# A change to a kernel

A Trainium2 kernel in Tile for eight cores. Each change is traced through the code before it is run; then its result is given, and at the end why.

## The inputs

From the reference program:

~~~python
D_MODEL = 1024
BATCH = 1
SEQ = 1024
DEPTH = 1
PLE_DIM = 256
D_MIX = D_MODEL
GDN_HEADS = 4
GDN_DK = 128
GDN_DV = 128
GDN_QK_W = GDN_HEADS * GDN_DK
GDN_V_W = GDN_HEADS * GDN_DV
GDN_CONV = 4
GDN_CHUNK = 64
CONF_CH = D_MIX - GDN_V_W
CONF_WIDTH = 31
N_GROUPS = 8
EXPERTS_PER_GROUP = 8
N_EXPERTS = N_GROUPS * EXPERTS_PER_GROUP
TOP_K = 2
D_EXPERT = 256
MOE_BLOCK = 128
EPS = 1e-6
IN_COLS = 2 * GDN_QK_W + 2 * GDN_V_W + 2 * GDN_HEADS + 2 * CONF_CH
kernel_name = 'hybrid_gdn_conformer_hmoe_block'
_drawn_inputs = setup_float32
def setup_float32(seed: int = 0) -> dict:
    key = jax.random.key(0)
    ks = jax.random.split(key, 24)
    f32 = jnp.float32
    def nrm(k, shape, scale):
        return jax.random.normal(k, shape, f32) * scale
    def gain(k, shape):
        return 1.0 + 0.05 * jax.random.normal(k, shape, f32)
    dt = jnp.exp(jax.random.uniform(ks[5], (DEPTH, GDN_HEADS), f32, np.log(1e-3), np.log(1e-1)))
    return {
        'x': nrm(ks[0], (BATCH, SEQ, D_MODEL), 1.0),
        'p': nrm(ks[1], (DEPTH, BATCH, SEQ, PLE_DIM), 1.0),
        'g_mix': gain(ks[2], (DEPTH, D_MODEL)),
        'w_in': nrm(ks[3], (DEPTH, D_MODEL, IN_COLS), D_MODEL ** -0.5),
        'w_conv_qkv': nrm(ks[4], (DEPTH, GDN_CONV, 2 * GDN_QK_W + GDN_V_W), GDN_CONV ** -0.5),
        'a_log': jnp.log(jax.random.uniform(ks[6], (DEPTH, GDN_HEADS), f32, 1.0, 16.0)),
        'dt_bias': dt + jnp.log(-jnp.expm1(-dt)),
        'g_gdn_out': gain(ks[7], (DEPTH, GDN_DV)),
        'b_glu': nrm(ks[8], (DEPTH, 2 * CONF_CH), 0.02),
        'w_conv_dw': nrm(ks[9], (DEPTH, CONF_WIDTH, CONF_CH), CONF_WIDTH ** -0.5),
        'b_conv_dw': nrm(ks[10], (DEPTH, CONF_CH), 0.02),
        'ln_conv_g': gain(ks[11], (DEPTH, CONF_CH)),
        'ln_conv_b': nrm(ks[12], (DEPTH, CONF_CH), 0.02),
        'w_out': nrm(ks[13], (DEPTH, D_MIX, D_MODEL), D_MIX ** -0.5),
        'g_moe': gain(ks[14], (DEPTH, D_MODEL)),
        'w_group_router': nrm(ks[15], (DEPTH, D_MODEL, N_GROUPS), D_MODEL ** -0.5),
        'w_expert_router': nrm(ks[16], (DEPTH, D_MODEL, N_EXPERTS), D_MODEL ** -0.5),
        'w_up': nrm(ks[17], (DEPTH, N_EXPERTS, D_MODEL, 2 * D_EXPERT), D_MODEL ** -0.5),
        'w_down': nrm(ks[18], (DEPTH, N_EXPERTS, D_EXPERT, D_MODEL), D_EXPERT ** -0.5),
        'g_ple': gain(ks[19], (DEPTH, D_MODEL)),
        'w_ple_gate': nrm(ks[20], (DEPTH, D_MODEL, D_MODEL), D_MODEL ** -0.5),
        'w_ple_proj': nrm(ks[21], (DEPTH, PLE_DIM, D_MODEL), PLE_DIM ** -0.5),
        'g_final': gain(ks[22], (D_MODEL,)),
    }
def setup_float32(seed=0):
    import zlib
    import numpy as np
    out = dict(_drawn_inputs(seed))
    spreads = {}
    factors = {'b_glu': 3.714, 'ln_conv_b': 4.496, 'g_ple': 6.908}
    for name, (base, spread) in spreads.items():
        noise = np.random.default_rng([zlib.crc32(name.encode()), seed]).standard_normal(out[name].shape)
        drawn = base * np.exp(spread * noise) if base else spread * noise
        out[name] = __import__('jax').numpy.asarray(drawn.astype(out[name].dtype))
    for name, factor in factors.items():
        out[name] = (out[name] * factor).astype(out[name].dtype)
    return out
def setup_inputs():
    return {k: jnp.asarray(v).astype(jnp.bfloat16) for k, v in setup_float32(0).items()}
~~~

## The kernel

This version passes the check below. Parts that the changes do not touch are left out, as marked.

~~~python
import math
import concourse.bass as bass
from concourse import mybir
from concourse.masks import make_identity
from concourse.libnrt import PhysicalAddress, get_dma_mask_from_physical, logical_to_physical_core_id
A = mybir.AluOpType
F = mybir.ActivationFunctionType
X = mybir.AxisListType
f32 = mybir.dt.float32
bf = mybir.dt.bfloat16
u32 = mybir.dt.uint32
ALL = [list(range(8))]
EPS = 1e-6
CAP = 16
def input_shard_spec():
    h4 = ("core_a", "core_b")
    return {
        "w_conv_dw": (None, None, h4),
        "b_conv_dw": (None, h4),
    }
def kernel(tc, ins, outs):
    nc = tc.nc
    out = outs[0]
    V, S, G, T = nc.vector, nc.scalar, nc.gpsimd, nc.tensor
# ... lines 25 to 34 left out
    with P0c as P0, PSc as PS:
        def ps(tag="ps"):
            return PS.tile([128, 512], f32, name=tag, tag=tag, bufs=5 if tag == "ps" else 3)
        def psb(tag="ps"):
            return PS.tile([128, 1024], bf, name=tag + "b", tag=tag, bufs=5 if tag == "ps" else 3)
        def a2a(o, i, pat="R P S F -> S P R F", rep=False):
            with tc.collective(replica_groups=ALL, shared_outs=[o], sems=1) as cc:
                (recv,) = cc.sems
                if rep:
                    inc = cc.remote_dma_broadcast_einops(o, i, remote_sem=recv, repeat=pat)
                else:
                    inc = cc.remote_dma_broadcast_einops(o, i, remote_sem=recv, rearrange=pat)
                cc.wait_inc(recv, inc, acquire=[o])
        t = lambda n, s, d=bf: P0.tile(s, d, name=n)
        wpp = t("wpp", [128, 2, 1024])
# ... lines 50 to 54 left out
        mixc = t("mixc", [128, 8, 64])
        mixg = t("mixg", [128, 8, 64])
        ident = t("ident", [128, 128])
        vT = t("vT", [128, 24], f32)
# ... lines 59 to 65 left out
        mhalf = t("mhalf", [128, 8], f32)
        phalf = t("phalf", [128, 8], f32)
        ones = t("ones", [128, 128])
# ... lines 69 to 71 left out
        P1 = P1c.__enter__()
        q1 = lambda n, s, d=bf: P1.tile(s, d, name=n)
        f2 = lambda n: P1.tile([128, 512], f32, name=n, tag="f2", bufs=4)
        PEc = tc.sbuf_pool(name="pe", bufs=1, side="right")
        PE_ = PEc.__enter__()
        qe = lambda n, s, d=bf: PE_.tile(s, d, name=n)
        wo = q1("wo", [128, 8, 1024])
        xm = PE_.tile([128, 4, 1024], bf, name="xm", tag="xmdw")
        xh = qe("xh", [32, 1024])
        wi = qe("wi", [128, 6, 8, 128])
# ... lines 82 to 92 left out
        cols = [512, 0, 1024, 2056, 2568, 1536]
        def ldw(b):
            nc.sync.dma_start(out=wi[:, b, :, :], in_=wik[:, :, bass.ds(hd * 128 + cols[b], 128)])
        S.dma_start(out=vA[0:8, :], in_=ins["g_mix"][0].rearrange("(k p) -> k p", p=128))
        for i in range(4):
            nc.sync.dma_start(out=xm[:, i, :], in_=x[bass.ds(j * 512 + 128 * i, 128), :])
        S.dma_start(out=wba[:], in_=wik[:, :, 2048:2056])
        S.dma_start(out=al4[:], in_=ins["a_log"][:, :].broadcast_to([128, 4]))
        S.dma_start(out=dt4[:], in_=ins["dt_bias"][:, :].broadcast_to([128, 4]))
# ... lines 102 to 127 left out
        nc.sync.dma_start(out=wo[:], in_=ins["w_out"][0].rearrange("(k p) c -> p k c", p=128))
        def ldu(e):
            nc.sync.dma_start(out=wu[:, e], in_=wup[bass.ds(pid * 64 + 8 * e, 8)].rearrange("k p c -> p k c"))
        def sel(o, pat, op, base, cm, fill=0.0):
            G.affine_select(o, o, pattern=pat, compare_op=op, fill=fill, base=base, channel_multiplier=cm)
        S.preload_act_table_set("natural_log_exp_and_others")
# ... lines 134 to 143 left out
        onef = q1("onef", [128, 128], f32)
# ... lines 145 to 153 left out
        pv = psb("pf")
        T.transpose(pv[:, 0:8], vA[0:8, :], ident[0:8, 0:8])
        V.tensor_copy(gA[:, 0:8], pv[:, 0:8])
        n1 = qe("n1", [128, 8, 544])
        jk_ = lambda: P1.tile([128, 1024], bf, name="junk", tag="f2", bufs=4)
        def tr_x(src, P, c0, w):
            pt = psb()
            for k in range(8):
                T.transpose(pt[:, k * 128 : k * 128 + w], src[:, k * 128 : k * 128 + 128], ident[0:P, 0:P])
            V.tensor_tensor(
                n1[:, :, c0 : c0 + w],
                pt[:].rearrange("p (k t) -> p k t", k=8)[:, :, 0:w],
                gA[:, 0:8].unsqueeze(2).broadcast_to([128, 8, w]),
                A.mult,
            )
# ... lines 169 to 173 left out
        pba = ps("pf")
# ... lines 175 to 187 left out
        R = qe("R", [128, 544], f32)
        pR = ps("pf")
        for i in range(4):
            T.matmul(pR[:, 128 * i : 128 * i + 128], lhsT=onef[:], rhs=dR[:, i, :], start=True, stop=True)
        pRh = ps("pf")
# ... lines 193 to 217 left out
        pvq = psb("pf")
# ... lines 219 to 237 left out
        oc = q1("oc", [128, 128])
# ... lines 239 to 247 left out
        vt = q1("vt", [128, 512])
        def proj(b):
            for hf in (1, 0):
                c = slice(272 * hf, 272 * hf + 272)
                pp_ = ps("pf" if b else "ps")
                for k in range(8):
                    T.matmul(pp_[:, 0:272], lhsT=wi[:, b, k, :], rhs=n1[:, k, c], start=(k == 0), stop=(k == 7))
                V.tensor_tensor(raw[:, b, c], pp_[:, 0:272], R[:, c], A.mult)
        def conv4(b):
            pc = ps("pf" if b else "ps")
            db = [1, 0, 2][b]
            for i in range(4):
                T.matmul(pc[:], lhsT=dq[:, 3 * i + db, :], rhs=raw[:, b, 29 + i : 29 + i + 512], start=(i == 0), stop=(i == 3))
            th = f2("th")
            S.activation(th[:], pc[:], F.Tanh, scale=0.5)
            dst = vt[:] if b == 2 else kq[:, b, :]
            V.scalar_tensor_tensor(dst, th[:], 1.0, pc[:], A.add, A.mult)
# ... lines 265 to 275 left out
        S.activation(ay, ay, F.Exp, scale=-1.0)
# ... lines 277 to 280 left out
        gt = gt_[:].rearrange("p (i c) -> p i c", i=4)
        for i in range(4):
            V.tensor_scalar(gt[:, i, :], tri[:], g[:, i : i + 1], None, A.mult)
        pg = ps("pf")
# ... lines 285 to 288 left out
        eg = sc[:, 24:40]
# ... lines 290 to 295 left out
        Dm = q1("Dm", [128, 512], f32)
# ... lines 297 to 301 left out
        kT, qT = kq[:, 0, :], kq[:, 1, :]
        k2 = P1.tile([128, 512], bf, name="k2", tag="kq2")
# ... lines 304 to 307 left out
        sk, br2, sq, ngc = sc[:, 40:44], sc[:, 44:48], sc[:, 48:52], sc[:, 52:56]
# ... lines 309 to 313 left out
        LT = q1("LT", [128, 4, 128])
        qkT = q1("qkT", [128, 4, 128])
        Dm3 = Dm[:].rearrange("p (i c) -> p i c", i=4)
        Tm = q1("Tm", [128, 4, 128])
        Um = q1("Um", [128, 4, 128])
# ... lines 319 to 355 left out
        vk = q1("vk", [128, 4, 256])
        kd = q1("kd", [128, 2, 4, 128])
# ... lines 358 to 374 left out
        dg = q1("dg", [128, 8, 128])
        G.tensor_tensor(dg[:], ident[:].unsqueeze(1).broadcast_to([128, 8, 128]), eg[:, 8:16].unsqueeze(2).broadcast_to([128, 8, 128]), A.mult)
        pvb = psb("pf")
# ... lines 378 to 386 left out
        bcv, ggo, bu, bgh = vB2[:, 0:1], vB2[:, 1:2], vB2[:, 2:3], vB2[:, 3:4]
        dwu = PE_.tile([128, 4096], bf, name="dwu", tag="xmdw")
        dw2 = dwu[:, 0:2048].rearrange("p (b g c) -> p b g c", b=2, g=16)
        u2 = dwu[:, 2048:3136].rearrange("p (b t) -> p b t", b=2)
        for hf in range(2):
            G.tensor_tensor(
                dwu[:, 1024 * hf : 1024 * hf + 1024].rearrange("p (a c) -> p a c", a=16),
                sel4[:].unsqueeze(1).broadcast_to([128, 16, 64]),
                vCT[:, 16 * hf : 16 * hf + 16].unsqueeze(2).broadcast_to([128, 16, 64]),
                A.mult,
            )
        G.memset(u2[64:128, :, 543:544], 0.0)
        fz = lambda n: P1.tile([128, 512], f32, name=n, tag="fz", bufs=3)
        u = qe("u", [128, 544])
        for hf in range(2):
            c = slice(272 * hf, 272 * hf + 272)
            pgt = ps("pf")
            for k in range(8):
                T.matmul(pgt[:, 0:272], lhsT=wi[:, 4, k, :], rhs=n1[:, k, c], start=(k == 0), stop=(k == 7))
            tg = fz("tg")
            V.tensor_tensor(tg[:, 0:272], pgt[:, 0:272], R[:, c], A.mult)
            S.activation(tg[:, 0:272], tg[:, 0:272], F.Tanh, scale=0.5, bias=bgh)
            pu = ps("pf")
            for k in range(8):
                T.matmul(pu[:, 0:272], lhsT=wi[:, 3, k, :], rhs=n1[:, k, c], start=(k == 0), stop=(k == 7))
            tu = fz("tu")
            V.tensor_tensor(tu[:, 0:272], pu[:, 0:272], R[:, c], A.mult)
            V.tensor_scalar(tu[:, 0:272], tu[:, 0:272], bu, None, A.add)
            V.scalar_tensor_tensor(u[:, c], tg[:, 0:272], 1.0, tu[:, 0:272], A.add, A.mult)
        V.tensor_scalar(u[:, 0:32], u[:, 0:32], jcol[:], None, A.mult)
        for b in range(2):
            V.tensor_copy(u2[0:64, b, 2:544], u[64 * b : 64 * b + 64, 2:544])
            V.tensor_copy(u2[64:128, b, 2:543], u[64 * b : 64 * b + 64, 3:544])
        wu = t("wu", [128, 8, 8, 512])
        wd = [None]
        def ldu(e):
            nc.sync.dma_start(out=wu[:, e], in_=wup[bass.ds(pid * 64 + 8 * e, 8)].rearrange("k p c -> p k c"))
        def ldd(e):
            nc.sync.dma_start(out=wd[0][:, e], in_=wdn[bass.ds(pid * 16 + 2 * e, 2)].rearrange("k p c -> p k c"))
        def ldue(es, src):
            for e in es:
                V.tensor_copy(wu[0:1, e, 0, 0:1], src)
            for e in es:
                ldu(e)
        V.tensor_copy(gmr[0:1, 0:1], u[0:1, 543:544])
        nc.sync.dma_start(out=gmr[:], in_=ins["g_moe"][:, :].broadcast_to([128, 1024]))
        ldue([0], u[0:1, 543:544])
        cT = q1("cT", [128, 8, 64])
        pcv = ps("pf")
        for g_ in range(16):
            for b in range(2):
                T.matmul(pcv[64 * b : 64 * b + 64, :], lhsT=dw2[:, b, g_, :], rhs=u2[:, b, 2 + 2 * g_ : 514 + 2 * g_], start=(g_ == 0), stop=(g_ == 15), tile_position=(0, 64 * b))
        S.activation(cT[:].rearrange("p a b -> p (a b)"), pcv[:], F.Identity, bias=bcv, scale=0.5)
        a2a(mixc[:], cT[:])
        ldue([1, 2], mixc[0:1, 0, 0:1])
        uw = q1("uw", [128, 4, 256])
        AT = q1("AT", [128, 2, 4, 128])
        for gp in range(2):
            for i in (2 * gp, 2 * gp + 1):
                pU = ps()
                T.matmul(pU[:, 0:256], lhsT=Um[:, i, :], rhs=vk[:, i, :], start=True, stop=True)
                if i % 2:
                    S.activation(uw[:, i, :], pU[:, 0:256], F.Copy, scale=br2[:, i : i + 1])
                else:
                    V.tensor_scalar(uw[:, i, :], pU[:, 0:256], br2[:, i : i + 1], None, A.mult)
            for h in range(2):
                rr = slice(64 * h, 64 * h + 64)
                pA = ps()
                T.matmul(pA[:, 0:256], lhsT=ident[:], rhs=dg[:, 4 * h + 2 * gp : 4 * h + 2 * gp + 2, :], start=True, stop=False, skip_group_check=True)
                for m in range(2):
                    i = 2 * gp + m
                    T.matmul(pA[:, 128 * m : 128 * m + 128], lhsT=uw[:, i, 128:256], rhs=kd[:, h, i, :], start=False, stop=(m == 1), skip_group_check=True)
                if h:
                    V.tensor_copy(AT[:, h, 2 * gp : 2 * gp + 2, :].rearrange("p i c -> p (i c)"), pA[:, 0:256])
                else:
                    S.activation(AT[:, h, 2 * gp : 2 * gp + 2, :].rearrange("p i c -> p (i c)"), pA[:, 0:256], F.Copy)
        Xf = q1("Xf", [128, 9, 128])
        Xp = q1("Xp", [128, 9, 128])
        V.memset(Xp[:, 0, :], 0.0)
        V.tensor_copy(Xf[:, 0, :], ident[:])
        for n in range(8):
            i, h = n // 2, n % 2
            rr = slice(64 * h, 64 * h + 64)
            pX2 = ps()
            T.matmul(pX2[:, 0:128], lhsT=kd[:, h, i, :], rhs=uw[:, i, 0:128], start=True, stop=(n == 0))
            if n:
                T.matmul(pX2[:, 0:128], lhsT=AT[:, h, i, :], rhs=Xp[:, n, :], start=False, stop=True)
            V.tensor_copy(Xp[:, n + 1, :], pX2[:, 0:128])
            if n < 7:
                pX1 = ps()
                T.matmul(pX1[:, 0:128], lhsT=AT[:, h, i, :], rhs=Xf[:, n, :], start=True, stop=True)
                S.activation(Xf[:, n + 1, :], pX1[:, 0:128], F.Copy)
        Sall = q1("Sall", [128, 8, 128])
        ex = tc.collective(replica_groups=ALL, shared_outs=[Sall[:], mixg[:]], sems=2)
        cc = ex.__enter__()
        inc0 = cc.remote_dma_broadcast_einops(Sall[:], Xp[:, 8, :], remote_sem=cc.sems[0], repeat="R P F -> S P R F")
        cc.wait_inc(cc.sems[0], inc0, acquire=[Sall[:]])
        ldue([3], Sall[0:1, 0, 0:1])
        proj(1)
        conv4(1)
        pGq = ps()
        for i in range(4):
            T.matmul(pGq[:, 128 * i : 128 * i + 128], lhsT=kT[:, 128 * i : 128 * i + 128], rhs=qT[:, 128 * i : 128 * i + 128], start=True, stop=True)
        V.tensor_tensor(qkT[:].rearrange("p i c -> p (i c)"), pGq[:], Dm[:], A.mult)
        pE = ps("pf")
        for i in range(4):
            T.matmul(pE[:, 128 * i : 128 * i + 128], lhsT=onef[:], rhs=gt[:, i, :], start=True, stop=True)
        egb = q1("egb", [128, 512])
        S.activation(egb[:], pE[:], F.Exp)
        Qd = q1("Qd", [128, 512])
        V.tensor_tensor(Qd[:], qT, egb[:], A.mult)
        Qe = q1("Qe", [128, 512])
        pQ = ps()
        for i in range(4):
            T.matmul(pQ[:, 128 * i : 128 * i + 128], lhsT=uw[:, i, 128:256], rhs=qkT[:, i, :], start=True, stop=True)
        V.tensor_tensor(Qe[:], Qd[:], pQ[:], A.add)
        pY = ps()
        for n in range(8):
            T.matmul(pY[:, 64 * n : 64 * n + 64], lhsT=Xf[:, n, :], rhs=Qe[:, 64 * n : 64 * n + 64], start=True, stop=True)
        Yt = q1("Yt", [128, 512])
        S.activation(Yt[:], pY[:], F.Copy)
        po_ = ps()
        for i in range(4):
            T.matmul(po_[:, 128 * i : 128 * i + 128], lhsT=uw[:, i, 0:128], rhs=qkT[:, i, :], start=(i == 0), stop=False, skip_group_check=True)
        for n in range(8):
            T.matmul(po_[:, 64 * n : 64 * n + 64], lhsT=Xp[:, n, :], rhs=Qe[:, 64 * n : 64 * n + 64], start=False, stop=False, skip_group_check=True)
        zs = q1("zs", [128, 512])
        pz = ps("pf")
        for k in range(8):
            T.matmul(pz[:], lhsT=wi[:, 5, k, :], rhs=n1[:, k, 32:544], start=(k == 0), stop=(k == 7))
        zr = fz("zr")
        V.tensor_tensor(zr[:], pz[:], R[:, 32:544], A.mult)
        tz = fz("tz")
        S.activation(tz[:], zr[:], F.Tanh, scale=0.5)
        V.tensor_scalar(zr[:], zr[:], ggo, None, A.mult)
        V.scalar_tensor_tensor(zs[:], tz[:], 1.0, zr[:], A.add, A.mult)
        q2 = P1.tile([128, 512], bf, name="q2", tag="kq2")
        V.scalar_tensor_tensor(q2[:], qT, 16.0 * 128.0 * EPS, qT, A.mult, A.mult)
        c2 = P1.tile([128, 512], bf, name="c2", tag="c2yg")
        mc = mixc[:].rearrange("p a b -> p (a b)")
        V.tensor_tensor(c2[:], mc, mc, A.mult)
        pS = ps("pf")
        for h in range(4):
            T.matmul(pS[:, 0:128], lhsT=oc[:], rhs=mc[:, 128 * h : 128 * h + 128], start=(h == 0), stop=(h == 3))
        for a, src in ((0, mc), (1, c2[:])):
            for h in range(4):
                T.matmul(pS[:, 128 + a : 129 + a], lhsT=src[:, 128 * h : 128 * h + 128], rhs=oc[:, 0:1], start=(h == 0), stop=(h == 3))
        lt_ = P1.tile([128, 512], f32, name="lt", tag="fz", bufs=3)
        mu = lt_[:, 0:128]
        V.tensor_copy(lt_[:, 0:130], pS[:, 0:130])
        v1, v2 = lt_[:, 130:131], lt_[:, 131:132]
        V.tensor_tensor(v1, lt_[:, 128:129], lt_[:, 128:129], A.mult)
        V.tensor_tensor(v1, lt_[:, 129:130], v1, A.subtract)
        V.tensor_scalar(v1, v1, 0.0, EPS, A.max, A.add)
        G.tensor_tensor(v1, v1, mhalf[:, 0:1], A.pow)
        dl = lt_[:, 256:384]
        V.tensor_scalar(dl, ident[:], v1, None, A.mult)
        cnb_ = P1.tile([128, 512], f32, name="cnb", tag="fz", bufs=3)
        cnb = cnb_[:].rearrange("p (i c) -> p i c", i=4)
        pS2 = ps("pf")
        T.matmul(pS2[:, 0:128], lhsT=onef[:], rhs=dl, start=True, stop=True)
        cn_ = P1.tile([128, 512], f32, name="cn", tag="fz", bufs=3)
        cn = cn_[:].rearrange("p (i c) -> p i c", i=4)
        V.tensor_tensor(cn, mc.rearrange("p (h c) -> p h c", h=4), mu.unsqueeze(1).broadcast_to([128, 4, 128]), A.subtract)
        for h in range(4):
            V.tensor_scalar(cn[:, h, :], cn[:, h, :], vT[:, 16 + h : 17 + h], None, A.mult)
        V.tensor_tensor(cn, cn, pS2[:, 0:128].unsqueeze(1).broadcast_to([128, 4, 128]), A.mult)
        tl_ = P1.tile([128, 512], f32, name="tl", tag="f2", bufs=4)
        tl = tl_[:].rearrange("p (i c) -> p i c", i=4)
        yc = q1("yc", [128, 4, 128])
        for h in range(4):
            S.activation(tl[:, h, :], cn[:, h, :], F.Tanh, bias=vT[:, 20 + h : 21 + h])
            V.tensor_scalar(cnb[:, h, :], cn[:, h, :], vT[:, 20 + h : 21 + h], None, A.add)
        for h in range(4):
            V.scalar_tensor_tensor(yc[:, h, :], tl[:, h, :], 1.0, cnb[:, h, :], A.add, A.mult)
        tc.keep_in_program_order(S.preload_act_table_set("natural_log_exp_and_others"))
        Sin = q1("Sin", [128, 128])
        o2 = q1("o2", [128, 512])
        oz = q1("oz", [128, 512])
        fr = f2("fr")
        frb = q1("frb", [128, 512])
        yg = P1.tile([128, 8, 64], bf, name="yg", tag="c2yg")
        with tc.manual_schedule(engines={mybir.EngineType.PE}):
            pM = ps()
            T.matmul(pM[:], lhsT=ones[:], rhs=q2[:], start=True, stop=False)
            V.tensor_scalar(Sin[:], Sall[:, bass.ds(vsl, 1), :].rearrange("p a b -> p (a b)"), jcol[:], None, A.mult)
            T.matmul(po_[:], lhsT=Sin[:], rhs=Yt[:], start=False, stop=True, skip_group_check=True)
            S.activation(o2[:], po_[:], F.Square)
            V.tensor_tensor(oz[:], po_[:], zs[:], A.mult)
            T.matmul(pM[:], lhsT=o128[:], rhs=o2[:], start=False, stop=True)
            S.activation(fr[:], pM[:], F.Ln, bias=eps2c[:])
            frb_i = S.activation(frb[:], fr[:], F.Exp, scale=-0.5)
            yg_i = V.tensor_tensor(yg[:].rearrange("p a b -> p (a b)"), oz[:], frb[:], A.mult)
            inc1 = cc.remote_dma_broadcast_einops(mixg[:], yg[:], remote_sem=cc.sems[1], rearrange="R P S F -> S P R F")
        cc.wait_inc(cc.sems[1], inc1, acquire=[mixg[:]])
        ex.__exit__(None, None, None)
        PEc.__exit__(None, None, None)
        PWc = tc.sbuf_pool(name="pw", bufs=1, side="right", reuse_waits="tile")
        PW = PWc.__enter__()
        wd[0] = PW.tile([128, 8, 2, 1024], bf, name="wd")
        V.tensor_copy(wd[0][0:1, 0:4, 0, 0:1], mixg[0:1, 0:4, 0:1])
        V.tensor_copy(wu[0:1, 4:6, 0, 0:1], mixg[0:1, 0:2, 0:1])
        for l, e in ((ldd, 0), (ldd, 1), (ldu, 4), (ldd, 2), (ldd, 3), (ldu, 5)):
# ... lines 590 to 592 left out
        for k in range(2):
            T.transpose(ptp[:, 128 * k : 128 * k + 128], po[:, 128 * k : 128 * k + 128], ident[:])
        if True:
            V.tensor_copy(pT[:].rearrange("p a b -> p (a b)"), ptp[:, 0:256])
        for n in range(2):
# ... lines 598 to 600 left out
            if True:
                S.activation(pph[:, 512 * n : 512 * n + 512], pz2[:], F.Copy, scale=0.5)
        phs = [ps("pf"), ps("pf")]
        for n in range(2):
            T.matmul(phs[n][:], lhsT=ident[:], rhs=xo[:, 512 * n : 512 * n + 512], start=True, stop=False)
            for h in range(4):
                T.matmul(phs[n][:], lhsT=yc[:, h, :], rhs=wo[:, 4 + h, 512 * n : 512 * n + 512], start=False, stop=False)
        for n in range(2):
            for h in range(4):
                T.matmul(phs[n][:], lhsT=mixg[:, 2 * h : 2 * h + 2, :], rhs=wo[:, h, 512 * n : 512 * n + 512], start=False, stop=(h == 3))
        P1c.__exit__(None, None, None)
        with tc.sbuf_pool(name="p2", bufs=1, reuse_waits="tile") as P2:
            q2_ = lambda n, s, d=bf: P2.tile(s, d, name=n)
            st = q2_("st", [128, 24], f32)
            jk = q2_("jk", [128, 512])
            hb = P2.tile([128, 1024], bf, name="hb", tag="hb")
            hT = P2.tile([128, 8, 128], bf, name="hT", tag="hT")
            def tr_h(src, dst, gv):
                for hf in range(2):
                    pt = psb()
                    for kk in range(4):
                        k = 4 * hf + kk
                        T.transpose(pt[:, 128 * kk : 128 * kk + 128], src[:, 128 * k : 128 * k + 128], ident[:])
                    if hf:
                        V.tensor_tensor(dst[:, 4:8, :], pt[:, 0:512].rearrange("p (k t) -> p k t", k=4), gv[:, 4:8].unsqueeze(2).broadcast_to([128, 4, 128]), A.mult)
                    else:
                        for k in range(4):
                            S.activation(dst[:, k, :], pt[:, 128 * k : 128 * k + 128], F.Copy, scale=gv[:, k : k + 1])
            rst_ = st[:, 2:3]
            xr = P2.tile([128, 1024], bf, name="xr", tag="xrof")
# ... lines 631 to 640 left out
            O = q2_("O", [128, 4, 8, 2, 16])
            def build_O(q):
                src = ps_[:].rearrange("p (c i) -> p c i", c=8)[:, :, 2 * q : 2 * q + 2]
                for ii in range(2):
                    r = V.tensor_tensor(O[:, q, :, ii, :], src[:, :, ii].unsqueeze(2).broadcast_to([128, 8, 16]), iob[:].unsqueeze(1).broadcast_to([128, 8, 16]), A.is_equal)
                return r
# ... lines 647 to 667 left out
            with tc.high_priority():
# ... lines 669 to 677 left out
                V.tensor_copy(fi[:, 2:4], i8[:, 8:10])
                V.scalar_tensor_tensor(fi[:, 4:6], fi[:, 0:1].broadcast_to([128, 2]), 8.0, fi[:, 2:4], A.mult, A.add)
                V.tensor_tensor(M12[:], iot[:].unsqueeze(1).broadcast_to([128, 2, 64]), fi[:, 4:6].unsqueeze(2).broadcast_to([128, 2, 64]), A.is_equal)
                for a in range(2):
                    T.matmul(pp2[:, 0:64], lhsT=ut[:], rhs=M12[:, a, :], start=(a == 0), stop=(a == 1))
# ... lines 683 to 686 left out
            with tc.collective(replica_groups=ALL, shared_outs=[r[:] for r in Xr], sems=4) as cc:
                incs = []
                for q in range(4):
                    Xs = P2.tile([128, 8, 8, 32], bf, name="Xs%d" % q, tag="xs", bufs=4)
                    for kp in range(4):
# ... lines 692 to 695 left out
                        dsti = Xs[:, :, 2 * kp : 2 * kp + 2, :].rearrange("p c k f -> p k c f")
                        src = pd[:].rearrange("p (k c f) -> p k c f", k=2, c=8)
                        if kp % 2:
                            S.activation(dsti, src, F.Copy)
                        else:
                            V.tensor_copy(dsti, src)
                    if q < 3:
                        build_O(q + 1)
                    incs.append(cc.remote_dma_broadcast_einops(Xr[q][:].rearrange("p r k f -> p r (k f)"), Xs[:].rearrange("p r k f -> p r (k f)"), remote_sem=cc.sems[q], rearrange="R P S F -> S P R F"))
                for q in range(4):
                    cc.wait_inc(cc.sems[q], incs[q], acquire=[Xr[q][:]])
            mreg.__exit__(None, None, None)
            wpg = [q2_("wpg%d" % a, [128, 4, 1024]) for a in range(2)]
            late = Xr[3][0:1, 0, 0, 0:1]
            for o in (wu[0:1, 6, 0, 0:1], wu[0:1, 7, 0, 0:1]) + tuple(wd[0][0:1, e, 0, 0:1] for e in range(4, 8)):
                G.tensor_copy(o, late)
            for l, e in ((ldd, 4), (ldd, 5), (ldu, 6), (ldd, 6), (ldu, 7), (ldd, 7)):
                l(e)
            pc2 = [ps("pf"), ps("pf")]
            Yps, Yrs, acts = {}, {}, {}
            def up(e):
                xq, io = Xr[e // 2], (e % 2) * 16
                pu = ps()
                for m in (0, 1, 2, 3):
                    for k in range(8):
                        T.matmul(pu[:, 128 * m : 128 * m + 128], lhsT=wu[:, e, k, 128 * m : 128 * m + 128], rhs=xq[:, :, k, io : io + 16], start=(k == 0), stop=(k == 7))
                ta = P2.tile([128, 256], f32, name="ta", tag="ta", bufs=2)
                S.activation(ta[:], pu[:, 0:256], F.Tanh, scale=0.5)
                V.scalar_tensor_tensor(ta[:], ta[:], 1.0, pu[:, 0:256], A.add, A.mult)
                act = P2.tile([128, 2, 128], bf, name="act", tag="act", bufs=2)
                V.tensor_tensor(act[:].rearrange("p a b -> p (a b)"), ta[:], pu[:, 256:512], A.mult)
                acts[e] = act
            def down(e):
                pc, ee = divmod(e, 2)
                if ee == 0:
                    Yps[pc] = P2.tile([128, 2, 1024], bf, name="Yp", tag="xs", bufs=4)
                    Yrs[pc] = P2.tile([128, 2, 1024], bf, name="Yr", tag="yr", bufs=3)
                Yp, act = Yps[pc], acts[e]
                for n in range(2):
                    py = ps()
                    for k in range(2):
                        T.matmul(py[:], lhsT=act[:, k, :], rhs=wd[0][:, e, k, 512 * n : 512 * n + 512], start=(k == 0), stop=(k == 1))
                    if n:
                        S.activation(Yp[:, ee, 512 * n : 512 * n + 512], py[:], F.Copy)
                    else:
                        V.tensor_copy(Yp[:, ee, 512 * n : 512 * n + 512], py[:])
                if pc == 3:
                    a2a(Yrs[pc][:, ee, :], Yp[:, ee, :], "R (S p) d -> S (R p) d")
                elif ee == 1:
                    a2a(Yrs[pc][:], Yp[:], "R (S p) i d -> S (R p) i d")
                    if pc < 2:
                        late = Yrs[pc][0:1, 0, 0:1]
                        G.tensor_copy(wpg[pc][0:1, 0, 0:1], late)
                        nc.sync.dma_start(out=wpg[pc][:], in_=ins["w_ple_gate"][0].rearrange("(k p) c -> p k c", p=128)[:, 4 * pc : 4 * pc + 4, :])
                        if pc == 1:
                            G.tensor_copy(gfin[0:1, 0:1], late)
                            nc.sync.dma_start(out=gfin[:], in_=ins["g_final"][:].unsqueeze(0).broadcast_to([128, 1024]))
            def comb(pc):
                for n in range(2):
                    for ee in range(2):
                        e = 2 * pc + ee
                        T.matmul(pc2[n][:], lhsT=Gm[:, e, :], rhs=Yrs[pc][:, ee, 512 * n : 512 * n + 512], start=(e == 0), stop=(e == 7))
            def overflow():
                nmax = nc.values_load(cmi[0:1, 0:1], min_val=0, max_val=256)
                with tc.If(nmax > CAP):
                    wuF = [P2.tile([128, 4, 512], bf, name="wuF%d" % a, tag="xs", bufs=4) for a in range(2)]
                    wdF = P2.tile([128, 2, 1024], bf, name="wdF", tag="xs", bufs=4)
                    wx = P2.tile([128, 2048], bf, name="wx", tag="xs", bufs=4)
                    xT = wx[:, 0:1024].rearrange("p (k t) -> p k t", k=8)
                    aF = wx[:, 1024:1280].rearrange("p (k t) -> p k t", k=2)
                    tF = P2.tile([128, 256], f32, name="tF", tag="ta", bufs=2)
                    fo = P2.tile([128, 256], f32, name="fo", tag="ta", bufs=2)
# ... lines 768 to 810 left out
            def gates():
                pct = ps("pf")
# ... lines 813 to 830 left out
                OG = P2.tile([128, 8, 8, 16], bf, name="OG", tag="hb2")
# ... lines 832 to 842 left out
            pwm2 = ps("pf")
# ... lines 844 to 860 left out
            hb2 = P2.tile([128, 1024], bf, name="hb2", tag="hb2")
            hT2 = P2.tile([128, 8, 128], bf, name="hT2", tag="hT")
# ... lines 863 to 872 left out
            pwm3 = ps("pf")
# ... lines 874 to 879 left out
            tq = P2.tile([128, 1024], bf, name="tq", tag="hb")
# ... lines 881 to 893 left out
            of = P2.tile([128, 1024], bf, name="of", tag="xrof")
            oa = [P2.tile([128, 8, 256], bf, name="oa%d" % n, tag="xs", bufs=4) for n in range(4)]
            with tc.collective(replica_groups=ALL, shared_outs=[o[:] for o in oa], sems=4) as cc:
# ... lines 897 to 899 left out
                for arm in tc.SwitchCoreId([mybir.EngineType.Pool]):
# ... lines 901 to 909 left out
                    if rank == 0:
                        for n in range(4):
                            cc.wait_inc(cc.sems[n], sum(m.bit_count() for m in masks), acquire=[oa[n][:]])
            with tc.If(pid == 0):
                for n in range(4):
# ... lines 915 to 920 left out
~~~

## The check

Each version is built for the chip and then run in the instruction-level simulator with its race detector on. The run must end, and the outputs must be finite and agree with the reference within bounds. A version can fail by a data race, a semaphore race, a deadlock, NaN or inf, wrong values, a read of memory that it has not written, or a refusal by the build. The simulator fills memory that was never written with NaN and refuses most reads of bytes that still belong to an earlier tile. Tile gives a tile its slot at its first write; tiles of one tag take their slots in the order in which the code first writes them, while other ready work may be reordered; a deadlock over slots is found when the kernel is built. The race detector takes semaphore waits and drains, with what follows from them, as order. Queue order serves between TensorE's matmuls and transposes, except in the row-tile case below; on another engine it does not order a compute instruction's write after an earlier compute instruction's read, whatever the distance. It also counts as data races, when nothing orders them, two engines on one PSUM bank and 32-partition quadrant, reads included; two matmuls from different row tiles of one tiling mode into one bank and quadrant; and two Pool instructions in which different Q7 cores both read or both write the same 16 partitions, the cores being counted from each operand's start partition. A wait on an engine's compute instruction covers its earlier compute instructions. Most reads of SBUF or PSUM bytes last written under another tensor's name are refused, padding included.

## Change 1, to the kernel above

~~~diff
--- before.py
+++ after.py
@@ -425,168 +425,185 @@
             nc.sync.dma_start(out=wd[0][:, e], in_=wdn[bass.ds(pid * 16 + 2 * e, 2)].rearrange("k p c -> p k c"))
         def ldue(es, src):
             for e in es:
-                V.tensor_copy(wu[0:1, e, 0, 0:1], src)
+                G.tensor_copy(wu[0:1, e, 0, 0:1], src)
             for e in es:
                 ldu(e)
         V.tensor_copy(gmr[0:1, 0:1], u[0:1, 543:544])
         nc.sync.dma_start(out=gmr[:], in_=ins["g_moe"][:, :].broadcast_to([128, 1024]))
-        ldue([0], u[0:1, 543:544])
+        ldue([0, 1], u[0:1, 543:544])
+        dE = P1.tile([128, 4, 128], bf, name="dE", tag="kq2")
+        G.tensor_tensor(dE[:], ident[:].unsqueeze(1).broadcast_to([128, 4, 128]), eg[:, 0:4].unsqueeze(2).broadcast_to([128, 4, 128]), A.mult)
+        proj(1)
+        conv4(1)
         cT = q1("cT", [128, 8, 64])
-        pcv = ps("pf")
-        for g_ in range(16):
-            for b in range(2):
-                T.matmul(pcv[64 * b : 64 * b + 64, :], lhsT=dw2[:, b, g_, :], rhs=u2[:, b, 2 + 2 * g_ : 514 + 2 * g_], start=(g_ == 0), stop=(g_ == 15), tile_position=(0, 64 * b))
-        S.activation(cT[:].rearrange("p a b -> p (a b)"), pcv[:], F.Identity, bias=bcv, scale=0.5)
-        a2a(mixc[:], cT[:])
-        ldue([1, 2], mixc[0:1, 0, 0:1])
         uw = q1("uw", [128, 4, 256])
         AT = q1("AT", [128, 2, 4, 128])
-        for gp in range(2):
-            for i in (2 * gp, 2 * gp + 1):
-                pU = ps()
-                T.matmul(pU[:, 0:256], lhsT=Um[:, i, :], rhs=vk[:, i, :], start=True, stop=True)
-                if i % 2:
-                    S.activation(uw[:, i, :], pU[:, 0:256], F.Copy, scale=br2[:, i : i + 1])
-                else:
-                    V.tensor_scalar(uw[:, i, :], pU[:, 0:256], br2[:, i : i + 1], None, A.mult)
-            for h in range(2):
-                rr = slice(64 * h, 64 * h + 64)
-                pA = ps()
-                T.matmul(pA[:, 0:256], lhsT=ident[:], rhs=dg[:, 4 * h + 2 * gp : 4 * h + 2 * gp + 2, :], start=True, stop=False, skip_group_check=True)
-                for m in range(2):
-                    i = 2 * gp + m
-                    T.matmul(pA[:, 128 * m : 128 * m + 128], lhsT=uw[:, i, 128:256], rhs=kd[:, h, i, :], start=False, stop=(m == 1), skip_group_check=True)
-                if h:
-                    V.tensor_copy(AT[:, h, 2 * gp : 2 * gp + 2, :].rearrange("p i c -> p (i c)"), pA[:, 0:256])
-                else:
-                    S.activation(AT[:, h, 2 * gp : 2 * gp + 2, :].rearrange("p i c -> p (i c)"), pA[:, 0:256], F.Copy)
-        Xf = q1("Xf", [128, 9, 128])
+        Xf = q1("Xf", [128, 8, 128])
         Xp = q1("Xp", [128, 9, 128])
-        V.memset(Xp[:, 0, :], 0.0)
-        V.tensor_copy(Xf[:, 0, :], ident[:])
-        for n in range(8):
-            i, h = n // 2, n % 2
-            rr = slice(64 * h, 64 * h + 64)
-            pX2 = ps()
-            T.matmul(pX2[:, 0:128], lhsT=kd[:, h, i, :], rhs=uw[:, i, 0:128], start=True, stop=(n == 0))
-            if n:
-                T.matmul(pX2[:, 0:128], lhsT=AT[:, h, i, :], rhs=Xp[:, n, :], start=False, stop=True)
-            V.tensor_copy(Xp[:, n + 1, :], pX2[:, 0:128])
-            if n < 7:
-                pX1 = ps()
-                T.matmul(pX1[:, 0:128], lhsT=AT[:, h, i, :], rhs=Xf[:, n, :], start=True, stop=True)
-                S.activation(Xf[:, n + 1, :], pX1[:, 0:128], F.Copy)
         Sall = q1("Sall", [128, 8, 128])
-        ex = tc.collective(replica_groups=ALL, shared_outs=[Sall[:], mixg[:]], sems=2)
-        cc = ex.__enter__()
-        inc0 = cc.remote_dma_broadcast_einops(Sall[:], Xp[:, 8, :], remote_sem=cc.sems[0], repeat="R P F -> S P R F")
-        cc.wait_inc(cc.sems[0], inc0, acquire=[Sall[:]])
-        ldue([3], Sall[0:1, 0, 0:1])
-        proj(1)
-        conv4(1)
-        pGq = ps()
-        for i in range(4):
-            T.matmul(pGq[:, 128 * i : 128 * i + 128], lhsT=kT[:, 128 * i : 128 * i + 128], rhs=qT[:, 128 * i : 128 * i + 128], start=True, stop=True)
-        V.tensor_tensor(qkT[:].rearrange("p i c -> p (i c)"), pGq[:], Dm[:], A.mult)
-        pE = ps("pf")
-        for i in range(4):
-            T.matmul(pE[:, 128 * i : 128 * i + 128], lhsT=onef[:], rhs=gt[:, i, :], start=True, stop=True)
-        egb = q1("egb", [128, 512])
-        S.activation(egb[:], pE[:], F.Exp)
         Qd = q1("Qd", [128, 512])
-        V.tensor_tensor(Qd[:], qT, egb[:], A.mult)
         Qe = q1("Qe", [128, 512])
-        pQ = ps()
-        for i in range(4):
-            T.matmul(pQ[:, 128 * i : 128 * i + 128], lhsT=uw[:, i, 128:256], rhs=qkT[:, i, :], start=True, stop=True)
-        V.tensor_tensor(Qe[:], Qd[:], pQ[:], A.add)
-        pY = ps()
-        for n in range(8):
-            T.matmul(pY[:, 64 * n : 64 * n + 64], lhsT=Xf[:, n, :], rhs=Qe[:, 64 * n : 64 * n + 64], start=True, stop=True)
         Yt = q1("Yt", [128, 512])
-        S.activation(Yt[:], pY[:], F.Copy)
-        po_ = ps()
-        for i in range(4):
-            T.matmul(po_[:, 128 * i : 128 * i + 128], lhsT=uw[:, i, 0:128], rhs=qkT[:, i, :], start=(i == 0), stop=False, skip_group_check=True)
-        for n in range(8):
-            T.matmul(po_[:, 64 * n : 64 * n + 64], lhsT=Xp[:, n, :], rhs=Qe[:, 64 * n : 64 * n + 64], start=False, stop=False, skip_group_check=True)
         zs = q1("zs", [128, 512])
-        pz = ps("pf")
-        for k in range(8):
-            T.matmul(pz[:], lhsT=wi[:, 5, k, :], rhs=n1[:, k, 32:544], start=(k == 0), stop=(k == 7))
-        zr = fz("zr")
-        V.tensor_tensor(zr[:], pz[:], R[:, 32:544], A.mult)
-        tz = fz("tz")
-        S.activation(tz[:], zr[:], F.Tanh, scale=0.5)
-        V.tensor_scalar(zr[:], zr[:], ggo, None, A.mult)
-        V.scalar_tensor_tensor(zs[:], tz[:], 1.0, zr[:], A.add, A.mult)
-        q2 = P1.tile([128, 512], bf, name="q2", tag="kq2")
-        V.scalar_tensor_tensor(q2[:], qT, 16.0 * 128.0 * EPS, qT, A.mult, A.mult)
-        c2 = P1.tile([128, 512], bf, name="c2", tag="c2yg")
-        mc = mixc[:].rearrange("p a b -> p (a b)")
-        V.tensor_tensor(c2[:], mc, mc, A.mult)
-        pS = ps("pf")
-        for h in range(4):
-            T.matmul(pS[:, 0:128], lhsT=oc[:], rhs=mc[:, 128 * h : 128 * h + 128], start=(h == 0), stop=(h == 3))
-        for a, src in ((0, mc), (1, c2[:])):
-            for h in range(4):
-                T.matmul(pS[:, 128 + a : 129 + a], lhsT=src[:, 128 * h : 128 * h + 128], rhs=oc[:, 0:1], start=(h == 0), stop=(h == 3))
-        lt_ = P1.tile([128, 512], f32, name="lt", tag="fz", bufs=3)
-        mu = lt_[:, 0:128]
-        V.tensor_copy(lt_[:, 0:130], pS[:, 0:130])
-        v1, v2 = lt_[:, 130:131], lt_[:, 131:132]
-        V.tensor_tensor(v1, lt_[:, 128:129], lt_[:, 128:129], A.mult)
-        V.tensor_tensor(v1, lt_[:, 129:130], v1, A.subtract)
-        V.tensor_scalar(v1, v1, 0.0, EPS, A.max, A.add)
-        G.tensor_tensor(v1, v1, mhalf[:, 0:1], A.pow)
-        dl = lt_[:, 256:384]
-        V.tensor_scalar(dl, ident[:], v1, None, A.mult)
-        cnb_ = P1.tile([128, 512], f32, name="cnb", tag="fz", bufs=3)
-        cnb = cnb_[:].rearrange("p (i c) -> p i c", i=4)
-        pS2 = ps("pf")
-        T.matmul(pS2[:, 0:128], lhsT=onef[:], rhs=dl, start=True, stop=True)
-        cn_ = P1.tile([128, 512], f32, name="cn", tag="fz", bufs=3)
-        cn = cn_[:].rearrange("p (i c) -> p i c", i=4)
-        V.tensor_tensor(cn, mc.rearrange("p (h c) -> p h c", h=4), mu.unsqueeze(1).broadcast_to([128, 4, 128]), A.subtract)
-        for h in range(4):
-            V.tensor_scalar(cn[:, h, :], cn[:, h, :], vT[:, 16 + h : 17 + h], None, A.mult)
-        V.tensor_tensor(cn, cn, pS2[:, 0:128].unsqueeze(1).broadcast_to([128, 4, 128]), A.mult)
-        tl_ = P1.tile([128, 512], f32, name="tl", tag="f2", bufs=4)
-        tl = tl_[:].rearrange("p (i c) -> p i c", i=4)
-        yc = q1("yc", [128, 4, 128])
-        for h in range(4):
-            S.activation(tl[:, h, :], cn[:, h, :], F.Tanh, bias=vT[:, 20 + h : 21 + h])
-            V.tensor_scalar(cnb[:, h, :], cn[:, h, :], vT[:, 20 + h : 21 + h], None, A.add)
-        for h in range(4):
-            V.scalar_tensor_tensor(yc[:, h, :], tl[:, h, :], 1.0, cnb[:, h, :], A.add, A.mult)
-        tc.keep_in_program_order(S.preload_act_table_set("natural_log_exp_and_others"))
         Sin = q1("Sin", [128, 128])
         o2 = q1("o2", [128, 512])
         oz = q1("oz", [128, 512])
-        fr = f2("fr")
         frb = q1("frb", [128, 512])
-        yg = P1.tile([128, 8, 64], bf, name="yg", tag="c2yg")
-        with tc.manual_schedule(engines={mybir.EngineType.PE}):
+        V.tensor_copy(Xf[:, 0, :], ident[:])
+        V.memset(Xp[:, 0, :], 0.0)
+        q2 = P1.tile([128, 512], bf, name="q2", tag="kq2")
+        exc = tc.collective(replica_groups=ALL, shared_outs=[Sall[:], mixc[:], mixg[:]], sems=3)
+        cc = exc.__enter__()
+        with tc.manual_schedule(engines={mybir.EngineType.PE, mybir.EngineType.DVE, mybir.EngineType.Activation}):
+            def mk_uw(gp):
+                for i in (2 * gp, 2 * gp + 1):
+                    pU = ps()
+                    T.matmul(pU[:, 0:256], lhsT=Um[:, i, :], rhs=vk[:, i, :], start=True, stop=True)
+                    if i % 2:
+                        S.activation(uw[:, i, :], pU[:, 0:256], F.Copy, scale=br2[:, i : i + 1])
+                    else:
+                        V.tensor_scalar(uw[:, i, :], pU[:, 0:256], br2[:, i : i + 1], None, A.mult)
+            def mk_AT(gp):
+                for h in range(2):
+                    pA = ps()
+                    T.matmul(pA[:, 0:256], lhsT=ident[:], rhs=dg[:, 4 * h + 2 * gp : 4 * h + 2 * gp + 2, :], start=True, stop=False, skip_group_check=True)
+                    for m in range(2):
+                        i = 2 * gp + m
+                        T.matmul(pA[:, 128 * m : 128 * m + 128], lhsT=uw[:, i, 128:256], rhs=kd[:, h, i, :], start=False, stop=(m == 1), skip_group_check=True)
+                    dst = AT[:, h, 2 * gp : 2 * gp + 2, :].rearrange("p i c -> p (i c)")
+                    if h:
+                        V.tensor_copy(dst, pA[:, 0:256])
+                    else:
+                        S.activation(dst, pA[:, 0:256], F.Copy)
+            pcv = ps("pf")
+            def taps(lo, hi):
+                for g_ in range(lo, hi):
+                    for b in range(2):
+                        T.matmul(pcv[64 * b : 64 * b + 64, :], lhsT=dw2[:, b, g_, :], rhs=u2[:, b, 2 + 2 * g_ : 514 + 2 * g_], start=(g_ == 0), stop=(g_ == 15), tile_position=(0, 64 * b))
+            TAP = [0, 2, 4, 7, 9, 12, 14, 16]
+            pks = {}
+            def kdm(n):
+                i, h = n // 2, n % 2
+                pks[n] = ps()
+                T.matmul(pks[n][:, 0:128], lhsT=kd[:, h, i, :], rhs=uw[:, i, 0:128], start=True, stop=(n == 0))
+            def xfm(n):
+                i, h = n // 2, n % 2
+                pX1 = ps()
+                T.matmul(pX1[:, 0:128], lhsT=AT[:, h, i, :], rhs=Xf[:, n, :], start=True, stop=True)
+                V.tensor_copy(Xf[:, n + 1, :], pX1[:, 0:128])
+            mk_uw(0)
+            kdm(0)
+            S.activation(Xp[:, 1, :], pks[0][:, 0:128], F.Copy)
+            mk_uw(1)
+            mk_AT(0)
+            kdm(1)
+            mk_AT(1)
+            pE = ps("pf")
+            T.matmul(pE[:], lhsT=ones[:], rhs=dE[:].rearrange("p i c -> p (i c)"), start=True, stop=True)
+            for n in range(1, 8):
+                i, h = n // 2, n % 2
+                T.matmul(pks[n][:, 0:128], lhsT=AT[:, h, i, :], rhs=Xp[:, n, :], start=False, stop=True)
+                S.activation(Xp[:, n + 1, :], pks[n][:, 0:128], F.Copy)
+                if n < 7:
+                    kdm(n + 1)
+                xfm(n - 1)
+                if n == 1:
+                    pGq = ps("pf")
+                    for i in range(4):
+                        T.matmul(pGq[:, 128 * i : 128 * i + 128], lhsT=kT[:, 128 * i : 128 * i + 128], rhs=qT[:, 128 * i : 128 * i + 128], start=True, stop=True)
+                    V.tensor_tensor(qkT[:].rearrange("p i c -> p (i c)"), pGq[:], Dm[:], A.mult)
+                if n == 2:
+                    V.tensor_tensor(Qd[:], qT, pE[:], A.mult)
+                if n == 3:
+                    pQ = ps("pf")
+                    for i in range(4):
+                        T.matmul(pQ[:, 128 * i : 128 * i + 128], lhsT=uw[:, i, 128:256], rhs=qkT[:, i, :], start=True, stop=True)
+                    V.tensor_tensor(Qe[:], Qd[:], pQ[:], A.add)
+                taps(TAP[n - 1], TAP[n])
+            inc0 = cc.remote_dma_broadcast_einops(Sall[:], Xp[:, 8, :], remote_sem=cc.sems[0], repeat="R P F -> S P R F")
+            S.activation(cT[:].rearrange("p a b -> p (a b)"), pcv[:], F.Identity, bias=bcv, scale=0.5)
+            inc2 = cc.remote_dma_broadcast_einops(mixc[:], cT[:], remote_sem=cc.sems[1], rearrange="R P S F -> S P R F")
+            cc.wait_inc(cc.sems[0], inc0, acquire=[Sall[:]])
+            pY = ps()
+            for n in range(8):
+                T.matmul(pY[:, 64 * n : 64 * n + 64], lhsT=Xf[:, n, :], rhs=Qe[:, 64 * n : 64 * n + 64], start=True, stop=True)
+            S.activation(Yt[:], pY[:], F.Copy)
+            pz = ps("pf")
+            for k in range(8):
+                T.matmul(pz[:], lhsT=wi[:, 5, k, :], rhs=n1[:, k, 32:544], start=(k == 0), stop=(k == 7))
+            zr = fz("zr")
+            V.tensor_tensor(zr[:], pz[:], R[:, 32:544], A.mult)
+            tz = fz("tz")
+            S.activation(tz[:], zr[:], F.Tanh, scale=0.5)
+            pl_ = S.preload_act_table_set("natural_log_exp_and_others")
+            po_ = ps()
+            for i in range(4):
+                T.matmul(po_[:, 128 * i : 128 * i + 128], lhsT=uw[:, i, 0:128], rhs=qkT[:, i, :], start=(i == 0), stop=False, skip_group_check=True)
+            for n in range(8):
+                T.matmul(po_[:, 64 * n : 64 * n + 64], lhsT=Xp[:, n, :], rhs=Qe[:, 64 * n : 64 * n + 64], start=False, stop=False, skip_group_check=True)
+            V.scalar_tensor_tensor(q2[:], qT, 16.0 * 128.0 * EPS, qT, A.mult, A.mult)
             pM = ps()
             T.matmul(pM[:], lhsT=ones[:], rhs=q2[:], start=True, stop=False)
+            V.tensor_scalar(zr[:], zr[:], ggo, None, A.mult)
             V.tensor_scalar(Sin[:], Sall[:, bass.ds(vsl, 1), :].rearrange("p a b -> p (a b)"), jcol[:], None, A.mult)
+            V.scalar_tensor_tensor(zs[:], tz[:], 1.0, zr[:], A.add, A.mult)
             T.matmul(po_[:], lhsT=Sin[:], rhs=Yt[:], start=False, stop=True, skip_group_check=True)
             S.activation(o2[:], po_[:], F.Square)
             V.tensor_tensor(oz[:], po_[:], zs[:], A.mult)
             T.matmul(pM[:], lhsT=o128[:], rhs=o2[:], start=False, stop=True)
+            fr = f2("fr")
             S.activation(fr[:], pM[:], F.Ln, bias=eps2c[:])
-            frb_i = S.activation(frb[:], fr[:], F.Exp, scale=-0.5)
-            yg_i = V.tensor_tensor(yg[:].rearrange("p a b -> p (a b)"), oz[:], frb[:], A.mult)
-            inc1 = cc.remote_dma_broadcast_einops(mixg[:], yg[:], remote_sem=cc.sems[1], rearrange="R P S F -> S P R F")
-        cc.wait_inc(cc.sems[1], inc1, acquire=[mixg[:]])
-        ex.__exit__(None, None, None)
+            S.activation(frb[:], fr[:], F.Exp, scale=-0.5)
+            yg = q1("yg", [128, 8, 64])
+            V.tensor_tensor(yg[:].rearrange("p a b -> p (a b)"), oz[:], frb[:], A.mult)
+            inc1 = cc.remote_dma_broadcast_einops(mixg[:], yg[:], remote_sem=cc.sems[2], rearrange="R P S F -> S P R F")
+            cc.wait_inc(cc.sems[1], inc2, acquire=[mixc[:]])
+            cc.wait_inc(cc.sems[2], inc1, acquire=[mixg[:]])
+            c2 = q1("c2", [128, 512])
+            mc = mixc[:].rearrange("p a b -> p (a b)")
+            V.tensor_tensor(c2[:], mc, mc, A.mult)
+            pS = ps("pf")
+            for h in range(4):
+                T.matmul(pS[:, 0:128], lhsT=oc[:], rhs=mc[:, 128 * h : 128 * h + 128], start=(h == 0), stop=(h == 3))
+            for a, src in ((0, mc), (1, c2[:])):
+                for h in range(4):
+                    T.matmul(pS[:, 128 + a : 129 + a], lhsT=src[:, 128 * h : 128 * h + 128], rhs=oc[:, 0:1], start=(h == 0), stop=(h == 3))
+            lt_ = P1.tile([128, 512], f32, name="lt", tag="fz", bufs=3)
+            mu = lt_[:, 0:128]
+            V.tensor_copy(lt_[:, 0:130], pS[:, 0:130])
+            v1, v2 = lt_[:, 130:131], lt_[:, 131:132]
+            V.tensor_tensor(v1, lt_[:, 128:129], lt_[:, 128:129], A.mult)
+            V.tensor_tensor(v1, lt_[:, 129:130], v1, A.subtract)
+            V.tensor_scalar(v1, v1, 0.0, EPS, A.max, A.add)
+            G.tensor_tensor(v1, v1, mhalf[:, 0:1], A.pow)
+            dl = lt_[:, 256:384]
+            V.tensor_scalar(dl, ident[:], v1, None, A.mult)
+            cnb_ = P1.tile([128, 512], f32, name="cnb", tag="fz", bufs=3)
+            cnb = cnb_[:].rearrange("p (i c) -> p i c", i=4)
+            pS2 = ps("pf")
+            T.matmul(pS2[:, 0:128], lhsT=onef[:], rhs=dl, start=True, stop=True)
+            cn_ = P1.tile([128, 512], f32, name="cn", tag="fz", bufs=3)
+            cn = cn_[:].rearrange("p (i c) -> p i c", i=4)
+            V.tensor_tensor(cn, mc.rearrange("p (h c) -> p h c", h=4), mu.unsqueeze(1).broadcast_to([128, 4, 128]), A.subtract)
+            for h in range(4):
+                V.tensor_scalar(cn[:, h, :], cn[:, h, :], vT[:, 16 + h : 17 + h], None, A.mult)
+            V.tensor_tensor(cn, cn, pS2[:, 0:128].unsqueeze(1).broadcast_to([128, 4, 128]), A.mult)
+            tl_ = P1.tile([128, 512], f32, name="tl", tag="f2", bufs=4)
+            tl = tl_[:].rearrange("p (i c) -> p i c", i=4)
+            yc = q1("yc", [128, 4, 128])
+            for h in range(4):
+                S.activation(tl[:, h, :], cn[:, h, :], F.Tanh, bias=vT[:, 20 + h : 21 + h])
+                V.tensor_scalar(cnb[:, h, :], cn[:, h, :], vT[:, 20 + h : 21 + h], None, A.add)
+            for h in range(4):
+                V.scalar_tensor_tensor(yc[:, h, :], tl[:, h, :], 1.0, cnb[:, h, :], A.add, A.mult)
+        exc.__exit__(None, None, None)
         PEc.__exit__(None, None, None)
         PWc = tc.sbuf_pool(name="pw", bufs=1, side="right", reuse_waits="tile")
         PW = PWc.__enter__()
         wd[0] = PW.tile([128, 8, 2, 1024], bf, name="wd")
-        V.tensor_copy(wd[0][0:1, 0:4, 0, 0:1], mixg[0:1, 0:4, 0:1])
-        V.tensor_copy(wu[0:1, 4:6, 0, 0:1], mixg[0:1, 0:2, 0:1])
-        for l, e in ((ldd, 0), (ldd, 1), (ldu, 4), (ldd, 2), (ldd, 3), (ldu, 5)):
+        G.tensor_copy(wd[0][0:1, 0:4, 0, 0:1], mixg[0:1, 0:4, 0:1])
+        G.tensor_copy(wu[0:1, 2:5, 0, 0:1], mixg[0:1, 0:3, 0:1])
+        for l, e in ((ldd, 0), (ldd, 1), (ldu, 2), (ldd, 2), (ldu, 3), (ldd, 3), (ldu, 4)):
             l(e)
         pT = q1("pT", [128, 2, 128])
         ptp = psb()
@@ -707,9 +724,9 @@
             mreg.__exit__(None, None, None)
             wpg = [q2_("wpg%d" % a, [128, 4, 1024]) for a in range(2)]
             late = Xr[3][0:1, 0, 0, 0:1]
-            for o in (wu[0:1, 6, 0, 0:1], wu[0:1, 7, 0, 0:1]) + tuple(wd[0][0:1, e, 0, 0:1] for e in range(4, 8)):
+            for o in tuple(wu[0:1, e, 0, 0:1] for e in range(5, 8)) + tuple(wd[0][0:1, e, 0, 0:1] for e in range(4, 8)):
                 G.tensor_copy(o, late)
-            for l, e in ((ldd, 4), (ldd, 5), (ldu, 6), (ldd, 6), (ldu, 7), (ldd, 7)):
+            for l, e in ((ldd, 4), (ldu, 5), (ldd, 5), (ldu, 6), (ldd, 6), (ldu, 7), (ldd, 7)):
                 l(e)
             pc2 = [ps("pf"), ps("pf")]
             Yps, Yrs, acts = {}, {}, {}
~~~

### Trace

1. Hunk by hunk.
- `ldue` writes its marker with `G.tensor_copy` instead of V. It now loads wu 0 and 1 after u, and the calls for 1–3 go away.
- New tile `dE`, tag "kq2" (shared with k2 and q2), is written by Pool from ident and `eg[:, 0:4]`. proj(1) and conv4(1) move ahead of the scan.
- Xf shrinks to 8 entries, egb goes, and yg and c2 become separate tiles without tag "c2yg".
- One collective with 3 semaphores replaces a2a(mixc) and the two-semaphore one; its outputs are Sall, mixc and mixg.
- One manual schedule over PE, DVE and Activation holds uw, AT, the scan, the conv taps, Qd/Qe, pY, po_, pM, yg and the layer norm.
- The markers for wd 0:4 and wu 2:5 are written by Pool; the late list is wu 5–7 and wd 4–7.

2. Weight loads. Is every slice loaded? wu: `ldue([0, 1], ...)`, then `(ldu, 2)`, `(ldu, 3)`, `(ldu, 4)`, then 5, 6, 7. That is 0..7 once each. wd: 0–3 early, 4–7 late. The marker `wu[0:1, 2:5, 0, 0:1]` is [1,3,1] and `mixg[0:1, 0:3, 0:1]` is [1,3,1]. All are SBUF operands starting at partition 0, legal for Pool, so the same Q7 core serves both sides. The wd marker is the first write into PW space after `PEc.__exit__`, with `reuse_waits="tile"`. Readers of the right-side pool (among them wi and n1 in pz, R in zr, dwu in taps) all precede it in code and depend on nothing that it produces.

3. Slot of "kq2". Its order of first writes is k2, dE, q2. dE waits for k2's readers, which lie in the earlier block; q2 is written by `V.scalar_tensor_tensor(q2[:], qT, ...)`, after pE's matmul has read dE. Could q2 be needed before dE is released? The pE matmul stands before the scan loop on PE, and q2 after it on DVE, so no cycle. Sizes are all 1024 bytes.

4. Value of pE. The old form was `onef` times `gt[:, i, :]`: the sum over p of tri[p,c]·g[p,i], then Exp into bf16. The new form is `ones` times diag(eg[:, i]), which gives eg[c,i] on every partition. Equality requires `eg[:, 0:4]` to be the exponential of that running sum. eg is `sc[:, 24:40]`, and dg takes 8:16 as scan decay factors; the lines writing eg (285–295) are left out. Rounding dE to bf16 is no coarser than the old bf16 egb. Moving operand [128,512] fits one bank. No printed line contradicts the meaning, and nothing printed proves it either.

5. Scan indices. Before the loop: kdm(0), Xp[1] from pks[0] (stop=True as n==0), kdm(1).
- Trip n=1: pks[1] gets AT[:,1,0] times Xp[1], copied to Xp[2]; kdm(2); xfm(0) reads Xf[0], writes Xf[1].
- Trip n=4: i=2, h=0, AT from mk_AT(1); Xp[5]; kdm(5); xfm(3) writes Xf[4].
- Trip n=7: Xp[8]; no kdm; xfm(6) writes Xf[7].

pY reads Xf[0..7], so 8 entries are enough; po_ reads Xp[0..7] and the send takes Xp[8]. Xp[0] and Xf[0] are written before the block.

6. Does the start flag of another matmul break pks[n]? Its `start=True` product is issued one trip before its `start=False` product, with xfm, pGq and taps between. The Trainium skill's PSUM page says the first matmul's clear reaches only its own bank and the quadrants written. Each of these tiles has its own bank, so the partial sum keeps its bits. po_ opens with one start on i=0 and later columns overwrite clear bits; its twelve start=False products keep the previous arrangement.

7. Slots of "ps", five. First writes: pU0, pU1, pks0, pU2, pU3, then pA, pA, pks1, pA, pA. The sixth needs pU0's reader, a V.tensor_scalar already earlier on DVE; the seventh needs pU1's, earlier on ACT. The eighth needs pks0's copy, placed before mk_uw(1). In the loop pks[n] is read before kdm(n+1), and pX1 is copied by V in the same trip. Later pY, po_ and pM are three at most. Every release comes earlier in program order on its engine.

8. Slots of "pf", three. pE is written before the loop, pGq at n=1, then pcv at the end of n=1 (its tile() call is earlier, but the slot comes at first write). That fills three. At n=2 `V.tensor_tensor(Qd[:], qT, pE[:], A.mult)` frees pE; pGq was freed at n=1. pQ at n=3 finds a free one. pcv is freed by cT's activation, before pz or pS need more. Does a deadlock arise? No: no reader stands after the later claimant that takes its slot.

9. Taps. TAP is 0,2,4,7,9,12,14,16; trips cover 0–1, 2–3, 4–6, 7–8, 9–11, 12–13, 14–15. So start at g_=0 and stop at g_=15 both occur. The two positions (0,0) and (0,64) are column tiles of one row tile, writing disjoint quadrants of pcv; the skill's PSUM page restricts row tiles only. The full-array matmuls between them go to other banks.

10. Tags "fz" and "f2". First writes continue tg, tu, tg, tu, zr, tz, lt, cn, cnb. The third slot back for cn is zr's, last read by the zs instruction on DVE, earlier; for cnb it is tz's, also read by zs. zr's in-place product with ggo must follow Tanh reading zr, which is earlier on ACT, and Tile supplies the wait. fr and tl come after their predecessors' readers.

11. Collective. Sends: Sall on sems[0], mixc on sems[1], mixg on sems[2], each with its own wait and its own increment, so no increment of one stream can meet another's wait. The data of the sends of Xp[8] and cT come from local work only. wait 0 gates Sin, which gates yg and send 2; waits 1 and 2 come after that send. Across eight cores no wait precedes the send of its own stream. mixc is read first by c2, after wait 1; mixg by the markers, after wait 2. The old a2a's wait is thus replaced. The waits stand inside the manual schedule; its effect on them beyond the named engines is not printed.

12. Activation order. tz's Tanh, then the natural-log preload, Square, Ln, Exp, then tl's Tanh. The skill's ScalarE page says a pass puts a load before each activation that needs one; this Tanh lies after Exp and costs time at most.

13. Operands. Qd and Qe take one PSUM input each on VectorE; Xp copies go PSUM to SBUF on ScalarE. Pool touches SBUF only: dE, markers, v1. Space: c2 and yg add 1024 bytes over their shared slot; egb frees 1024 and Xf 256, so the net is −256.

14. Weighing. No race, cycle, unwritten read or build obstacle followed from the printed lines. The riskiest new access is pE's use of `eg[:, 0:4]`, bounded by the eg slice and the left-out lines; next is slot reuse under the three-engine fixed order, closed by Qd's read of pE before pQ. The forecast is a pass, with wrong values as the main remaining risk.

Verdict before the run: it passes the check (chance of passing: 75 in 100).

### Result

The version passed the check.

## Why change 1 passed

A near version read memory that it had not written, or went out of bounds:

~~~text
concourse.bass_interp.WorkerFailure: Worker process crashed during simulation: 1 (exit code 1), 2 (exit code 1), 3 (exit code 1), 4 (exit code 1), 5 (exit code 1), 6 (exit code 1), 7 (exit code 1), 8 (exit code 1)
Worker 1 raised RuntimeError: Attempt to read data for sbuf tensor Xp_775 (id: 96) accessed memory that's uninitialized
(The other workers' errors are in this exception's `raised`, and on stderr.)
~~~

From that version to this one:

~~~diff
--- before.py
+++ after.py
@@ -451,4 +451,5 @@
         frb = q1("frb", [128, 512])
         V.tensor_copy(Xf[:, 0, :], ident[:])
+        V.memset(Xp[:, 0, :], 0.0)
         q2 = P1.tile([128, 512], bf, name="q2", tag="kq2")
         exc = tc.collective(replica_groups=ALL, shared_outs=[Sall[:], mixc[:], mixg[:]], sems=3)
~~~

The place that the near version breaks is slot 0 of `Xp`. The scan writes only slots 1 to 8: `Xp[:, 1, :]` from `pks[0]`, then `Xp[:, n + 1, :]` for n = 1 to 7, and its recurrence reads `Xp[:, n, :]` from n = 1. Nothing in the scan therefore needs slot 0. The `po_` loop does: `for n in range(8)` takes `lhsT=Xp[:, n, :]`, and at n = 0 that is the slot no scan step fills. `V.memset(Xp[:, 0, :], 0.0)`, moved to just after Xf's first copy, is its only writer.

The near version differs by exactly that line, and its message says `sbuf tensor Xp_775` "accessed memory that's uninitialized". The message does not name the instruction; the n = 0 `po_` matmul is the likely reader, since the other printed reads of Xp, the scan and the send, take slots 1 to 8. In the kernel before the change the same memset stood ahead of the scan.

The deciding rule comes from the check and the message: most reads of bytes never written are refused, as the message shows for `Xp`. Zero is also the value needed, the state before the first chunk; another value there was not run.

On a chip. No chip run of this version is shown, and a pass in the simulator leaves that open.

The trace in hindsight. Step 5 decided it: it noted "po_ reads Xp[0..7]" and "Xp[0] and Xf[0] are written before the block", which is the very pair of lines the near version breaks. It did not single this out as the riskiest access; step 14 named pE's use of `eg[:, 0:4]` instead. Step 4 rested on the left-out lines that write eg; the pass settles in the simulator that those values agree within bounds. Step 11 left open how `wait_inc` acts inside the manual schedule: it only declares the gain, and the later reads of Sall, mixc and mixg wait for it. The fixed-order slot doubts of steps 7, 8 and 10 are settled for this build.

To carry over. When a recurrence is rewritten so that its first trip is peeled off, check every other loop that still reads the state array from index 0, and find the line that writes that slot under that name.
